# A change to a kernel

A Trainium2 kernel in raw Bass. Each change is traced through the code before it is run; then its result is given, and at the end why.

## The inputs

From the reference program:

~~~python
D_MODEL = 1024
BATCH = 1
SEQ = 1024
DEPTH = 1
DEC_BATCH = 1
DEC_SEQ = 64
PAST_LEN = 1024
CHUNK = 64
NORM_EPS = 1e-6
LOG_FLOOR = 1e-30
HG_HEADS = 4
HG_DK = 128
HG_DV = 128
HG_KW = HG_HEADS * HG_DK
HG_W = HG_HEADS * HG_DV
GLA_HEADS = 4
GLA_DK = 64
GLA_DV = 128
GLA_KW = GLA_HEADS * GLA_DK
GLA_W = GLA_HEADS * GLA_DV
GLA_GATE_RANK = 16
GLA_GATE_NORM = 16.0
IN_SPLITS = (HG_KW, HG_KW, HG_W, HG_W, GLA_KW, GLA_KW, GLA_W, GLA_W, GLA_GATE_RANK, D_MODEL, D_MODEL)
IN_COLS = sum(IN_SPLITS)
N_GROUPS = 4
EXPERTS_PER_GROUP = 8
N_EXPERTS = N_GROUPS * EXPERTS_PER_GROUP
TOPK_IN_GROUP = 2
D_EXPERT = 512
MOE_BLOCK = 128
kernel_name = 'hybrid_hgrn2_gla_hmoe_stream_step'
_drawn_inputs = setup_inputs
def setup_inputs(seed: int = 0) -> dict:
    key = jax.random.key(seed)
    ks = jax.random.split(key, 32)
    f32 = jnp.float32
    def nrm(k, shape, scale):
        return jax.random.normal(k, shape, f32) * scale
    D = D_MODEL
    return {
        'x_prompt': nrm(ks[0], (BATCH, SEQ, D), 1.0),
        'x_sample': nrm(ks[1], (DEC_BATCH, DEC_SEQ, D), 1.0),
        'c_prompt': nrm(ks[2], (BATCH, D), 1.0),
        'c_sample': nrm(ks[3], (DEC_BATCH, D), 1.0),
        'state_hgrn': nrm(ks[4], (DEPTH, DEC_BATCH, HG_HEADS, HG_DK, HG_DV), 0.5),
        'state_gla': nrm(ks[5], (DEPTH, DEC_BATCH, GLA_HEADS, GLA_DK, GLA_DV), 2.0),
        'w_ada': nrm(ks[6], (DEPTH, D, 6 * D), 0.5 * D ** -0.5),
        'b_ada': nrm(ks[7], (DEPTH, 6 * D), 0.02),
        'norm_mix': 1.0 + nrm(ks[8], (DEPTH, D), 0.02),
        'norm_ffn': 1.0 + nrm(ks[9], (DEPTH, D), 0.02),
        'w_in': nrm(ks[10], (DEPTH, D, IN_COLS), D ** -0.5),
        'hg_lb': nrm(ks[11], (DEPTH, HG_KW), 0.5),
        'hg_onorm': 1.0 + nrm(ks[12], (DEPTH, HG_DV), 0.02),
        'w_gk2': nrm(ks[13], (DEPTH, GLA_GATE_RANK, GLA_KW), GLA_GATE_RANK ** -0.5),
        'b_gk': nrm(ks[14], (DEPTH, GLA_KW), 0.1),
        'gla_onorm': 1.0 + nrm(ks[15], (DEPTH, GLA_DV), 0.02),
        'w_br_a': nrm(ks[16], (DEPTH, HG_W, D), HG_W ** -0.5),
        'w_br_b': nrm(ks[17], (DEPTH, GLA_W, D), GLA_W ** -0.5),
        'w_out': nrm(ks[18], (DEPTH, D, D), D ** -0.5),
        'w_rg': nrm(ks[19], (DEPTH, D, N_GROUPS), D ** -0.5),
        'b_rg': nrm(ks[20], (DEPTH, N_GROUPS), 0.01),
        'w_re': nrm(ks[21], (DEPTH, D, N_EXPERTS), D ** -0.5),
        'b_re': nrm(ks[22], (DEPTH, N_EXPERTS), 0.01),
        'w_e_gate': nrm(ks[23], (DEPTH, N_EXPERTS, D, D_EXPERT), D ** -0.5),
        'w_e_up': nrm(ks[24], (DEPTH, N_EXPERTS, D, D_EXPERT), D ** -0.5),
        'w_e_down': nrm(ks[25], (DEPTH, N_EXPERTS, D_EXPERT, D), D_EXPERT ** -0.5),
        'norm_final': 1.0 + nrm(ks[26], (D,), 0.02),
    }
def setup_inputs(seed=0):
    import zlib
    import numpy as np
    out = dict(_drawn_inputs(seed))
    spreads = {}
    factors = {'state_hgrn': 8.0,
     'norm_ffn': 5.388,
     'hg_onorm': 8.0,
     'gla_onorm': 8.0,
     'b_rg': 8.0,
     'b_re': 8.0,
     'norm_final': 2.776}
    for name, (base, spread) in spreads.items():
        noise = np.random.default_rng([zlib.crc32(name.encode()), seed]).standard_normal(out[name].shape)
        drawn = base * np.exp(spread * noise) if base else spread * noise
        out[name] = __import__('jax').numpy.asarray(drawn.astype(out[name].dtype))
    for name, factor in factors.items():
        out[name] = (out[name] * factor).astype(out[name].dtype)
    return out
~~~

## The kernel

This version passes the check below. Parts that the changes do not touch are left out, as marked.

~~~python
from contextlib import ExitStack
from dataclasses import dataclass
from typing import Callable
import numpy as np
import concourse.bass as bass
from concourse import mybir
F32 = mybir.dt.float32
F32R = mybir.dt.float32r
BF16 = mybir.dt.bfloat16
I32 = mybir.dt.int32
U32 = mybir.dt.uint32
ALU = mybir.AluOpType
ACT = mybir.ActivationFunctionType
AX = mybir.AxisListType
P = 128
D = 1024
KD = D // P
T_PROMPT = 1024
T_SAMPLE = 64
T = T_PROMPT + T_SAMPLE
NT = T_PROMPT // P
TILES = [(i * P, P) for i in range(NT)] + [(T_PROMPT, T_SAMPLE)]
COLS = [(0, 364), (364, 364), (728, 360)]
DV = 128
HG_HEADS, HG_DK = 4, 128
GLA_HEADS, GLA_DK, RANK = 4, 64, 16
# ... lines 27 to 43 left out
def reach(eng, sem, n):
    if n > 0:
        eng.wait_ge(sem, n)
class Stage:
    def __init__(self, nc, name):
        self.nc, self.name, self.ctx, self.sems, self.soft, self.starts = nc, name, ExitStack(), [], [], {}
# ... lines 50 to 57 left out
    def over(self, name, other, start, shape, dtype=F32):
        return self.nc.alloc_sbuf_tensor_at(f"{self.name}_{name}", shape, dtype, offset=self.starts[other] + start)
    def psum(self, name, shape, dtype=F32):
        return self.ctx.enter_context(self.nc.psum_tensor(f"{self.name}_psum_{name}", shape, dtype))
    def sem(self, name):
        s = self.nc.alloc_semaphore(f"{self.name}_{name}")
        self.sems.append(s)
# ... lines 65 to 73 left out
    def clear(self):
        self.nc.clear_and_free_semaphores(self.sems + self.soft)
        self.nc.all_engine_barrier()
def raise_to_start(sp, stage):
    for s in stage.sems:
# ... lines 79 to 81 left out
    nc.tensor.matmul(out, lhs[0], rhs[1], start=False, stop=False)
    return nc.tensor.matmul(out, lhs[1], rhs[0], start=False, stop=stop)
@dataclass
# ... lines 85 to 99 stand in the diff
def condition(nc, a, s, h, h_hi, h_lo, ident, eps, spaces):
# ... lines 101 to 120 stand in the diff
    place = {j: i for i, j in enumerate(ORDER)}
    rows_zero, mod_zero, ident_ready, zeroed = s.sem("rows_zero"), s.sem("mod_zero"), s.sem("ident_ready"), s.sem("zeroed")
    eps_ready, small_in, bias_in = s.sem("eps_ready"), s.sem("small_in"), s.sem("bias_in")
    ada_in = [s.sem(f"ada_in{j}") for j in range(FIRST)]
    x_in = [s.sem(f"rows_in{t}") for t in range(NT + 1)]
    c_act, c_dve, c_turned, c_ready = s.sem("c_act"), s.sem("c_dve"), s.sem("c_turned"), s.sem("c_ready")
    ada_done, ada_kept = s.sem("ada_done"), s.sem("ada_kept")
    mod_turned, affine_ready = s.sem("mod_turned"), s.sem("affine_ready")
    sumsq, rstd_act, rstd_dve = s.sem("sumsq"), s.sem("rstd_act"), s.sem("rstd_dve")
    x_normed, x_turned, turned_act, turned_dve = s.sem("x_normed"), s.sem("x_turned"), s.sem("turned_act"), s.sem("turned_dve")
    h_full, hi_done, lo_done = s.sem("h_full"), s.sem("hi_done"), s.sem("lo_done")
    w_ada = a["w_ada"].rearrange("l (k p) c -> p (l k) c", p=P)
    bias = a["b_ada"].rearrange("l (j r c) -> l j r c", r=4, c=P)
    def rows_of(t):
        t0, n = TILES[t]
        return (a["x_prompt"][0, t0:t0 + n, :] if t < NT else a["x_sample"][0]), n
# ... lines 137 to 141 left out
    def loads(sp):
# ... lines 143 to 148 left out
        load_rows(sp, 2)
        load_rows(sp, 3)
        sp.wait_ge(mod_zero, 1)
# ... lines 152 to 157 stand in the diff
        load_ada(sp, 1)
        load_ada(sp, 3)
    def set_up(pool):
        nc.gpsimd.memset(ident[:], 0.0).then_inc(zeroed, 1)
        nc.gpsimd.memset(eps[:, :], EPS).then_inc(eps_ready, 1)
        nc.gpsimd.memset(stat[:, :, :], 1.0).then_inc(rows_zero, 1)
        pool.wait_ge(zeroed, 1)
# ... lines 165 to 173 stand in the diff
        if t == 0:
            act.wait_ge(rows_zero, 1)
        if t >= 2:
            act.wait_ge(sumsq, t - 1)
        nc.scalar.activation(junk[t % 2][0:n, :], x[t][0:n, :], ACT.Square, scale=float(D) ** -0.5,
                             accum_out=stat[0:n, 0, t:t + 1]).then_inc(sumsq, 1)
    def root(act, i):
        ta, tb = GROUPS[i]
        act.wait_ge(sumsq, tb)
        nc.scalar.activation(stat[:, 1, ta:tb], stat[:, 0, ta:tb], ACT.Ln, bias=eps[:, :]).then_inc(rstd_act, 1)
        act.wait_ge(rstd_act, 2 * i + 1)
        nc.scalar.activation(stat[:, 2, ta:tb], stat[:, 1, ta:tb], ACT.Exp, scale=-0.5).then_inc(rstd_act, 1)
    def keep_turned_act(act, t):
        t0, n = TILES[t]
        act.wait_ge(x_turned, t + 1)
        nc.scalar.activation(xT[:, 0:KD // 2, t0:t0 + n], p_x[t % 2][:, 0:KD // 2, 0:n], ACT.Copy).then_inc(turned_act, 1)
    def normalise(act):
# ... lines 191 to 193 left out
        nc.scalar.activation(c_tmp[:, :], c_tmp[:, :], ACT.Exp, scale=-1.0).then_inc(c_act, 1)
        act.wait_ge(c_act, 2)
        nc.scalar.activation(c_tmp[:, :], c_tmp[:, :], ACT.Ln, bias=1.0).then_inc(c_act, 1)
# ... lines 197 to 224 stand in the diff
        q = [stat[:, j, ta:tb] for j in range(6)]
        dve.wait_ge(rstd_act, 2 * i + 2)
# ... lines 227 to 232 left out
    def scale_rows(dve, t):
        n = TILES[t][1]
        if t >= NXN:
            dve.wait_ge(x_turned, t - NXN + 1)
        nc.vector.tensor_scalar(xn[t % NXN][0:n, :], x[t][0:n, :], stat[0:n, 5, t:t + 1], None, ALU.mult).then_inc(x_normed, 1)
    def keep_turned_dve(dve, t):
        t0, n = TILES[t]
        dve.wait_ge(x_turned, t + 1)
        nc.vector.tensor_copy(xT[:, KD // 2:KD, t0:t0 + n], p_x[t % 2][:, KD // 2:KD, 0:n]).then_inc(turned_dve, 1)
    def keep_ada(dve, j):
        dve.wait_ge(ada_done, place[j] + 1)
        if j == ORDER[0]:
            dve.wait_ge(bias_in, 64)
        for r in range(4):
            rr = slice(32 * r, 32 * r + 2)
            m = nc.vector.tensor_tensor(mod[rr, j, :], p_ada[place[j] % 2][rr, :], mod[rr, j, :], ALU.add)
        m.then_inc(ada_kept, 1)
    def set_affine(dve, half):
        dve.wait_ge(mod_turned, half + 1)
        ks = slice(half * (KD // 2), (half + 1) * (KD // 2))
        turned = p_turn[:, 2 * half:2 * half + 2, :].rearrange("p j (r g) -> p j r g", r=4)[:, :, :, 0:2]
        nc.vector.tensor_copy(shift[:, ks, :], turned[:, 0])
        nc.vector.scalar_tensor_tensor(out=scale[:, ks, :], in0=turned[:, 1], scalar=1.0,
                                       in1=norm_cols[:, ks].unsqueeze(2).broadcast_to([P, KD // 2, 2]),
                                       op0=ALU.add, op1=ALU.mult).then_inc(affine_ready, 1)
    def prepare(dve):
        V = nc.vector
        dve.wait_ge(c_act, 3)
        V.scalar_tensor_tensor(out=c_tmp[:, :], in0=small[0:2 * KD, :], scalar=0.0, in1=c_tmp[:, :],
                               op0=ALU.min, op1=ALU.subtract).then_inc(c_dve, 1)
# ... lines 263 to 265 left out
        V.tensor_copy(c_cols[:, :, :], p_small[:, 0:2 * KD].rearrange("p (g k) -> p k g", g=2)).then_inc(c_ready, 1)
        V.tensor_copy(norm_cols[:, :], p_small[:, 2 * KD:3 * KD]).then_inc(c_ready, 1)
        dve.wait_ge(c_ready, 2)
        newton(dve, 0)
# ... lines 270 to 294 stand in the diff
            pe.wait_ge(ada_kept, place[j] - 1)
        for k in range(KD):
            for r in range(4):
                m = nc.tensor.matmul(p_ada[place[j] % 2][32 * r:32 * r + 2, :], c_cols[:, k, :],
                                     w[j][:, k, r * P:(r + 1) * P], start=(k == 0), stop=(k == KD - 1))
        m.then_inc(ada_done, 1)
    def turn_mod(pe, half):
        pe.wait_ge(ada_kept, 2 * half + 2)
# ... lines 303 to 333 stand in the diff
    SUB = [2 if kind == "gla" else 1 for kind, _ in UNITS]
    NS = [(NT + 1) * n for n in SUB]
# ... lines 336 to 343 left out
    def column(u, name):
        kind, i = UNITS[u]
        if kind == "hg":
            return {"z": Z_HG, "q": Q_HG, "v0": V_HG, "g0": G_HG, "x0": GATE_A + i * P, "x1": GATE_A + i * P + P}[name] + i * P
        base = {"q": Q_GLA, "k": K_GLA, "v0": V_GLA + i * P, "v1": V_GLA + P + i * P, "g0": G_GLA + i * P, "g1": G_GLA + P + i * P}
        base.update({f"x{n}": GATE_B + n * P + 3 * i * P for n in range(4)})
        return base[name] + i * P
# ... lines 351 to 371 left out
    loads = [b for b, c in order if c == 0 and b[1] != "logit"]
# ... lines 373 to 378 left out
    with Stage(nc, "x") as s:
        ones, mean, filled_in = s.sb("ones", [P, P]), s.sb("mean", [P, P]), s.sem("filled_in")
        w = s.sb("w", [P, 2, KD, P])
        w_hi, w_lo = s.sb("w_hi", [P, 2, KD, P], F32R), s.sb("w_lo", [P, 2, KD, P], F32R)
# ... lines 383 to 389 left out
        lr_w, lr = s.sb("lr_w", [P, KD, RANK]), s.sb("lr", [RANK, T])
        lr_hi, lr_lo = s.sb("lr_hi", [P, KD, RANK], F32R), s.sb("lr_lo", [P, KD, RANK], F32R)
# ... lines 392 to 394 left out
        q, b, ke, qe = s.sb("q", [P, T]), s.sb("b", [P, T]), s.sb("ke", [P, T]), s.sb("qe", [P, T])
        v, g = [v0, s.sb("v1", [P, T])], [g0, s.sb("g1", [P, T])]
        lev = s.sb("lev", [P, NL, T])
        s.sb("rest", [P, 64])
        late_mod = s.sb("late_mod", [P, KD, P])
        spaces = {"c_cols": s.sb("c_cols", [P, KD, 2]), "scale": s.sb("scale", [P, KD, 2]), "shift": s.sb("shift", [P, KD, 2]),
                  "stat": s.sb("stat", [P, 6, NT + 1]), "norm_cols": s.sb("norm_cols", [P, KD])}
        late = [s.over(f"late_{name}", name, 0, [P, 2, 512]) for name in ("v1", "g1", "lr")]
        land = h.over("land", "lo", 0, [P, KD, T])
        gates = [(v[1], g[1])] + [(t1, tg) if i % 2 else (x[0], x[1]) for i in range(1, KD)]
        p_proj, p_sc = s.psum("proj", [P, 2, 512]), s.psum("sc", [P, 2, 512])
        p_tok, p_o, p_u = s.psum("tok", [P, 512]), s.psum("o", [P, 2, 512]), s.psum("u", [P, 512])
        lr_in, lr_split, lr_done, lr_kept = s.sem("lr_in"), s.sem("lr_split"), s.sem("lr_done"), s.sem("lr_kept")
        w_in = [s.sem(f"w_in{i}") for i in range(2)]
        w_hi_done, w_lo_done = s.sem("w_hi_done"), s.sem("w_lo_done")
        proj_done, proj_kept = s.sem("proj_done"), s.sem("proj_kept")
# ... lines 411 to 427 left out
            s.sem("a_done"), s.sem("b_done_m"), s.sem("a_gated"), s.sem("b_gated"), s.sem("piece_done"))
        m_hi_done, m_lo_done = s.sem("m_hi_done"), s.sem("m_lo_done")
# ... lines 430 to 438 stand in the diff
        late_bias_rows = a["b_ada"].rearrange("l (j r c) -> l j r c", r=4, c=P)
        mod_rows = mod_d.rearrange("g (j r c) -> g j r c", r=4, c=P)
        LATE_FIRST, LATE_CHUNKS = 2 * D // 512, {3: (0, 3), 4: (3, 6), 5: (6, 8)}
        late_at = {}
        for u_, (ja, jb) in LATE_CHUNKS.items():
            points = [(u_, name, c) for name in middle(u_)[:3] for c in range(NC)]
            for i_, p in enumerate(range(4 * ja, 4 * jb)):
                late_at.setdefault(points[len(points) * i_ // (4 * (jb - ja))], []).append(p)
        w_cols = a["w_in"].rearrange("l (k p) c -> p (l k) c", p=P)
        w_branch = [a[name].rearrange("l (k p) c -> p (l k) c", p=P) for name in ("w_br_a", "w_br_b")]
        w_out = a["w_out"].rearrange("l (k p) c -> p (l k) c", p=P)
        NB, LAST, MIX_ROWS = KD // 2, HG_HEADS - 1, [4, 5, 6, 7, 0, 1, 2]
        bank_a, bank_b = [p_sc[:, 0], p_sc[:, 1], p_o[:, 1]], [p_proj[:, 0], p_proj[:, 1], p_o[:, 0]]
# ... lines 452 to 454 left out
        def out_landed(u, sub):
            return 16 * (sum(1 for n in SUB[:u] if n > sub))
# ... lines 457 to 472 stand in the diff
                    for r in range(4):
                        sp.dma_start(late_mod[32 * r:32 * r + 2], late_bias_rows[:, LATE_FIRST:, r, :].partition_broadcast(2)).then_inc(late_bias, 16)
                for p in [p for c in range(NC) for p in late_at.get((*loads[n - 1], c), ())] if n else ():
                    if p == 0:
                        sp.wait_ge(o_out[1], out_landed(NU, 1))
                        sp.wait_ge(proj_done, place[(1, "logit"), NC - 1] + 1)
# ... lines 479 to 482 left out
            def branch_weights(i):
                n = len(loads) + i
                sp.wait_ge(w_lo_done, n - 1)
                for half in range(2):
                    sp.dma_start(w[:, n % 2, half * NB:(half + 1) * NB], w_branch[half][:, :, i * P:(i + 1) * P]).then_inc(w_in[n % 2], 16)
            def gate_rows(i):
                for half in range(2):
                    sp.dma_start(gates[i][half][:, :], gate_d[i + half * KD]).then_inc(gate_in[i % 2], 16)
# ... lines 491 to 499 left out
            sp.wait_ge(proj_done, len(order))
            sp.wait_ge(o_out[0], out_landed(NU - 1, 0))
            for n, row in enumerate(MIX_ROWS):
                sp.dma_start(land[:, row, :], mix_d[row]).then_inc(land_in[n // NB], 16)
# ... lines 504 to 509 left out
            for i in range(3, KD):
# ... lines 511 to 517 left out
                if i >= 4:
                    sp.dma_start(ahead["w"][:, i - 4, :], w_out[:, i - 4, :]).then_inc(ahead["w_in"][i - 4], 16)
            sp.wait_ge(late_out, 64)
        @block.gpsimd
        def _(pool):
# ... lines 523 to 540 stand in the diff
                if i < 2:
                    pool.wait_ge(proj_done, place[loads[n - 2], NC - 1] + 1)
                else:
# ... lines 544 to 547 left out
            for n, row in enumerate(MIX_ROWS):
                pool.wait_ge(land_in[n // NB], 16 * NB if n < NB else 16 * (len(MIX_ROWS) - NB))
                nc.gpsimd.tensor_copy(h_hi[:, row, :], land[:, row, :]).then_inc(mix_hi_done, 1)
# ... lines 551 to 553 left out
        def _(pe):
            def project(u, name, c):
                c0, n = COLS[c]
                e = place[(u, name), c]
                reach(pe, proj_kept, e - 1)
                if name == "logit":
                    i = UNITS[u][1]
                    nc.tensor.matmul(p_proj[:, e % 2, 0:n], gk2[:, i * P:(i + 1) * P], lr[:, c0:c0 + n],
                                     start=True, stop=True).then_inc(proj_done, 1)
                    return
                i = load_no[u, name]
                if c == 0:
                    reach(pe, w_lo_done, i + 1)
                for k_ in range(KD):
                    m = split_matmul(nc, p_proj[:, e % 2, 0:n], (w_hi[:, i % 2, k_, :], w_lo[:, i % 2, k_, :]),
                                     (h_hi[:, k_, c0:c0 + n], h_lo[:, k_, c0:c0 + n]), k_ == 0, k_ == KD - 1)
                m.then_inc(proj_done, 1)
            def late_ada(u, name, c):
                for p in late_at.get((u, name, c), ()):
                    j, q_ = divmod(p, 4)
# ... lines 574 to 582 left out
            def turn(u, i):
                t0, n = TILES[i]
                reach(pe, tok_kept, u * (NT + 1) + i)
                nc.tensor.transpose(p_tok[0:n, 0:P], ke[:, t0:t0 + n], ident[:, :])
                for sub in range(SUB[u]):
                    m = nc.tensor.transpose(p_tok[0:n, (1 + sub) * P:(2 + sub) * P], v[sub][:, t0:t0 + n], ident[:, :])
                m.then_inc(tok_turned, 1)
            def scores(u, j):
                i, sub = divmod(j, SUB[u])
                t0, n = TILES[i]
# ... lines 593 to 605 left out
            def outputs(u, j):
                i, sub = divmod(j, SUB[u])
                t0, n = TILES[i]
# ... lines 609 to 623 left out
                nc.tensor.matmul(p_u[ch, 0:DV], tok[0:n, i % 2, 0, ch], vt[0:n, :], start=True, stop=True).then_inc(u_done, 1)
            def mean_square(u, sub, c):
# ... lines 626 to 628 left out
                nc.tensor.matmul(p_tok[:, 0:n], mean[:, :], t1[:, c0:c0 + n], start=True, stop=True).then_inc(ms_done, 1)
            def last_square(c):
# ... lines 631 to 637 left out
                nc.tensor.matmul((p_u if c == 1 else p_tok)[:, 0:n], mean[:, :], t1[:, c0:c0 + n], start=True, stop=True).then_inc(ms_done, 1)
            def branch_product(i, row, c, out, start, stop):
                c0, n = COLS[c]
                slot = (len(loads) + i) % 2
                return split_matmul(nc, out[:, 0:n], (w_hi[:, slot, row, :], w_lo[:, slot, row, :]),
                                    (h_hi[:, row, c0:c0 + n], h_lo[:, row, c0:c0 + n]), start, stop)
            def branch_b(i, c):
                pe.wait_ge(w_lo_done, len(loads) + i + 1)
# ... lines 646 to 651 left out
                for row in range(NB, KD):
                    if i == 0 and c == 0:
                        pe.wait_ge(mix_lo_done, row - NB + 1)
                    m = branch_product(i, row, c, bank_b[c], row == NB, row == KD - 1)
                m.then_inc(b_done_m, 1)
            def branch_a(i, c, rows):
# ... lines 658 to 662 left out
                for row in rows:
                    if i == 0 and c == 0 and row != LAST:
                        pe.wait_ge(mix_lo_done, NB + row + 1)
                    if i == 0 and row == LAST:
                        pe.wait_ge(last_lo, c + 1)
# ... lines 668 to 710 stand in the diff
            for u in range(NU):
                for n_, name in enumerate(middle(u)):
# ... lines 713 to 728 left out
                turn(u, 0)
                for j in range(NS[u]):
                    if j + 1 < NS[u]:
                        if (j + 1) % SUB[u] == 0:
                            turn(u, (j + 1) // SUB[u])
# ... lines 734 to 754 left out
        def _(act):
            nc.scalar.preload_act_table_set("natural_log_exp_and_others")
            def keep(u, name, c):
# ... lines 758 to 771 left out
                if name == "logit":
                    i = UNITS[u][1]
                    nc.scalar.activation(dst[:, c0:c0 + n], bank[:, 0:n], ACT.Identity, bias=b_gk[:, i:i + 1]).then_inc(proj_kept, 1)
                elif name == "q" and not HG[u]:
                    nc.scalar.activation(dst[:, c0:c0 + n], bank[:, 0:n], ACT.Copy, scale=float(GLA_DK) ** -0.5).then_inc(proj_kept, 1)
# ... lines 777 to 811 left out
            def ends(u):
# ... lines 813 to 816 left out
                nc.scalar.activation(qe[:, :], b[:, :], ACT.Exp).then_inc(eb_done, 1)
                nc.scalar.activation(eb_last[:, u % 2, 0:NT], b[:, P - 1:T_PROMPT:P], ACT.Exp).then_inc(eb_done, 1)
                nc.scalar.activation(eb_last[:, u % 2, NT:NT + 1], b[:, T - 1:T], ACT.Exp).then_inc(eb_done, 1)
# ... lines 820 to 849 left out
            def keep_output(u, j):
                i, sub = divmod(j, SUB[u])
                t0, n = TILES[i]
                reach(act, o_done, J0[u] + j + 1)
                nc.scalar.activation(v[sub][:, t0:t0 + n], p_o[:, j % 2, 0:n], ACT.Copy).then_inc(o_kept, 1)
            def keep_tok(u, i):
                t0, n = TILES[i]
                reach(act, tok_turned, u * (NT + 1) + i + 1)
                reach(act, u_done, J0[u] + (i - 1) * SUB[u])
                nc.scalar.activation(tok[0:n, i % 2, 0:1 + SUB[u], :], p_tok[0:n, 0:(1 + SUB[u]) * P].rearrange("p (a c) -> p a c", c=P),
                                     ACT.Copy).then_inc(tok_kept, 1)
            def square(u, sub):
                reach(act, o_kept, J0[u + 1])
                reach(act, b_done, (NT + 1) * min(u + 2, NU))
                reach(act, o_scaled, H0[u] + sub)
                nc.scalar.activation(t1[:, :], v[sub][:, :], ACT.Square).then_inc(o_sq, 1)
            def rstd_part(u, sub, c):
                c0, n = COLS[c]
                reach(act, ms_done, (H0[u] + sub) * NC + c + 1)
                nc.scalar.activation(t1[:, c0:c0 + n], p_tok[:, 0:n], ACT.Ln, bias=eps[:, :]).then_inc(rstd_ln, 1)
            def rstd(u, sub):
                reach(act, rstd_ln, (H0[u] + sub + 1) * NC)
                nc.scalar.activation(t1[:, :], t1[:, :], ACT.Exp, scale=-0.5).then_inc(rstd_done, 1)
# ... lines 873 to 876 left out
            def states_out(u):
                kind, i = UNITS[u]
                prompt, sample = outs[kind]
                for dst, slot, last in ((prompt, 0, NT), (sample, 3, NT + 1)):
# ... lines 881 to 888 stand in the diff
                nc.scalar.activation(lr[:, c0:c0 + n], low, ACT.Copy).then_inc(lr_kept, 1)
            act.wait_ge(lr_in, 48)
# ... lines 891 to 895 left out
            for u in range(NU):
# ... lines 897 to 900 left out
                if u:
                    square(u - 1, 0)
# ... lines 903 to 1037 left out
        def _(dve):
# ... lines 1039 to 1127 left out
            def advance(u, j):
# ... lines 1129 to 1136 left out
                V.scalar_tensor_tensor(out=state[:, to, :], in0=state[:, of, :], scalar=eb_last[:, u % 2, i:i + 1],
                                       in1=p_u[:, 0:DV], op0=ALU.mult, op1=ALU.add).then_inc(state_ready, 1)
            low_no = 0
            def next_low():
# ... lines 1141 to 1145 left out
                V.tensor_tensor(w_lo[:, n % 2], w[:, n % 2], w_hi[:, n % 2].bitcast(F32), ALU.subtract).then_inc(w_lo_done, 1)
                low_no += 1
            def mix_low(n):
                row = MIX_ROWS[n]
                dve.wait_ge(mix_hi_done, n + 1)
                V.tensor_tensor(h_lo[:, row, :], land[:, row, :], h_hi[:, row, :].bitcast(F32), ALU.subtract).then_inc(mix_lo_done, 1)
# ... lines 1152 to 1162 left out
            def last_low(c):
                c0, n = COLS[c]
                dve.wait_ge(last_hi, c + 1)
                V.tensor_tensor(h_lo[:, LAST, c0:c0 + n], v[0][:, c0:c0 + n], h_hi[:, LAST, c0:c0 + n].bitcast(F32),
                                ALU.subtract).then_inc(last_lo, 1)
            def gate_b(i, c):
                c0, n = COLS[c]
                dve.wait_ge(b_done_m, i * NC + c + 1)
                V.tensor_tensor(merged[:, i, c0:c0 + n], gates[i][1][:, c0:c0 + n], bank_b[c][:, 0:n], ALU.mult).then_inc(b_gated, 1)
            def gate_a(i, c):
                c0, n = COLS[c]
# ... lines 1174 to 1178 left out
            def merged_low(i, c0, n):
                dve.wait_ge(m_hi_done, i + 1 if n == T else i + 1 + [x for x, _ in COLS].index(c0))
                V.tensor_tensor(m_lo[:, i, c0:c0 + n], merged[:, i, c0:c0 + n], m_hi[:, i, c0:c0 + n].bitcast(F32),
                                ALU.subtract).then_inc(m_lo_done, 1)
            def keep_late(u):
# ... lines 1184 to 1186 left out
                for j in range(ja, jb):
                    at = (1 + j - ja) * P
                    for r in range(4):
                        rr = slice(32 * r, 32 * r + 2)
                        m = V.tensor_tensor(late_mod[rr, j, :], p_u[rr, at:at + P], late_mod[rr, j, :], ALU.add)
# ... lines 1192 to 1206 stand in the diff
            dve.wait_ge(sc_zero, 1)
            decay_log(0)
# ... lines 1209 to 1321 left out
def out_router(nc, a, mod_d, x2_d, h2_d, m_hi, m_lo, ident, consts, route, early, ahead):
    NTT = NT + 1
    eid, pos, wts, m_all = route["eid"], route["pos"], route["wts"], route["m_all"]
    with Stage(nc, "o") as s:
        w = ahead["w"]
        w_hi, w_lo = s.sb("w_hi", [P, KD, D], F32R), s.sb("w_lo", [P, KD, D], F32R)
# ... lines 1328 to 1339 left out
        w_in = ahead["w_in"]
        x_in, x2_out, h2_out = ([s.sem(f"{name}{i}") for i in range(2)] for name in ("x_in", "x2_out", "h2_out"))
        w_hi_done, w_lo_done = s.sem("w_hi_done"), s.sem("w_lo_done")
        rows_in, rows_scaled, small_in, ready = s.sem("rows_in"), s.sem("rows_scaled"), s.sem("small_in"), s.sem("ready")
        m_done, m_gated, x2_ready, sumsq, rstd_act, rstd_dve = (
# ... lines 1345 to 1366 left out
        def x_rows(t):
            t0, n = TILES[t]
            return (a["x_prompt"][0, t0:t0 + n, :] if t < NT else a["x_sample"][0]), n
        @block.sync
        def _(sp):
# ... lines 1372 to 1387 left out
            def store(t):
                t0, n = TILES[t]
# ... lines 1390 to 1400 left out
            def weights(i):
                part, e, half = weight_order()[i]
# ... lines 1403 to 1602 left out
        def _(pe):
            def project(t, half):
                t0, n = TILES[t]
# ... lines 1606 to 1613 left out
            def turn(t):
                n = TILES[t][1]
                reach(pe, h2_ready, t + 1)
                if t:
                    reach(pe, hT_ready, t)
                for k in range(KD):
                    m = nc.tensor.transpose(p_h[:, k, 0:n], h2[0:n, t % 2, k * P:(k + 1) * P], ident[0:n, 0:n])
                m.then_inc(h2_turned, 1)
# ... lines 1622 to 1682 left out
F = 512
# ... lines 1684 to 1701 left out
def experts(nc, a, mod_d, x2_d, outs, consts, route, table_d, h2_d, y_d, ident, early):
    N, KF, HALF = CAP, F // P, 512
    order = weight_order()
    place = {m: i for i, m in enumerate(order)}
    with Stage(nc, "e") as s:
        w, w_in = early["w"], early["w_in"]
# ... lines 1708 to 1715 left out
        p_x, p_y = s.psum("x", [P, KD, N]), s.psum("y", [P, D])
        p_g, p_u, p_h = s.psum("g", [P, F]), s.psum("u", [P, F]), s.psum("h", [P, KF, N])
        p_c = s.psum("c", [P, 512])
        NTT = NT + 1
        NK = 2 * NTT
# ... lines 1721 to 1726 left out
        first, base, slot, over = (s.sb(x, [P, NK]) for x in ("first", "base", "slot", "over"))
        dest = s.sb("dest", [P, NK], I32)
        before, owner = s.sb("before", [1, NOVER, NE]), s.sb("owner", [1, NOVER])
# ... lines 1730 to 1735 left out
        hi_done, lo_done = ({m: s.sem(f"{m}_{x}_done") for m in "gud"} for x in ("hi", "lo"))
        x_turned, x_hi_done, x_lo_done = s.sem("x_turned"), s.sem("x_hi_done"), s.sem("x_lo_done")
# ... lines 1738 to 1764 left out
        y1, junk = s.over("y1", "d_lo", 0, [P, 3, D]), s.over("junk", "d_lo", 12 * D, [P, D])
# ... lines 1766 to 1772 left out
        y_scaled, y_summed, y_gated, x3_ready, sumsq, rstd_act, rstd_dve, out_ready, out_done = (
# ... lines 1774 to 1786 left out
        def _(sp):
# ... lines 1788 to 1816 left out
            for t in range(NTT):
                t0, n = TILES[t]
                sp.dma_start(ys[0:n, t], y_rows[t0:t0 + n]).then_inc(y_in[t], 16)
            for t in range(NTT):
                t0, n = TILES[t]
# ... lines 1822 to 1907 left out
        def _(act):
# ... lines 1909 to 1974 left out
            def square(t):
                n = TILES[t][1]
                act.wait_ge(x3_ready, t + 1)
                if t:
                    act.wait_ge(sumsq, t)
                nc.scalar.activation(junk[0:n, :], x3[t][0:n], ACT.Square, scale=float(D) ** -0.5,
                                     accum_out=stat[0:n, 0, t:t + 1]).then_inc(sumsq, 1)
            def root(i):
                ta, tb = GROUPS[i]
                n = TILES[ta][1]
                act.wait_ge(sumsq, tb)
                nc.scalar.activation(stat[0:n, 1, ta:tb], stat[0:n, 0, ta:tb], ACT.Ln, bias=consts["eps"][0:n, :]).then_inc(rstd_act, 1)
                act.wait_ge(rstd_act, 2 * i + 1)
                nc.scalar.activation(stat[0:n, 2, ta:tb], stat[0:n, 1, ta:tb], ACT.Exp, scale=-0.5).then_inc(rstd_act, 1)
# ... lines 1989 to 2224 left out
def program(nc, a, outs, scratch):
    with Stage(nc, "all") as s:
        ident = s.sb("ident", [P, P])
# ... lines 2228 to 2244 left out
                 "w_in": [wo.sem(f"w_in{i}") for i in range(4)]}
        with Stage(nc, "h") as h:
            h_hi = h.sb("hi", [P, KD, T], F32R)
            h_lo = h.sb("lo", [P, KD, T], F32R)
# ... lines 2249 to 2285 left out
~~~

## The check

Each version is built for the chip and then run in the instruction-level simulator with its race detector on. The run must end, and the outputs must be finite and agree with the reference within bounds. A version can fail by a data race, a semaphore race, a deadlock, NaN or inf, wrong values, a read of memory that it has not written, or a refusal by the build. The simulator fills memory that was never written with NaN and refuses most reads of bytes that still belong to an earlier tile.

## Change 1, to the kernel above

~~~diff
--- before.py
+++ after.py
@@ -85,15 +85,17 @@
 class Conditioning:
     loads: Callable
     more_loads: Callable
+    last_rows: Callable
+    full_rows: Callable
     set_up: Callable
     round_channels: Callable
     normalise: Callable
-    affine: Callable
     prepare: Callable
     keep_ada: Callable
     set_affine: Callable
     low_channels: Callable
     turn_rows: Callable
+    turn: Callable
     ada: Callable
     turn_mod: Callable
     sems: list
@@ -101,20 +103,23 @@
     AC = 512
     FIRST = 2 * D // AC
     GROUPS = [(0, 3), (3, 6), (6, NT + 1)]
-    NXN = 4
+    NXN, NHF, HK = 3, 6, KD // 2
+    THIRDS = [[(c0, min(c0 + n, T_PROMPT) - c0, 0)] + ([(T_PROMPT, c0 + n - T_PROMPT, 1)] if c0 + n > T_PROMPT else []) for c0, n in COLS]
+    PIECES = [(half * HK + k, c) for half in range(2) for c in range(len(COLS)) for k in range(HK)]
+    TILES_OF = [-(-(c0 + n) // P) for c0, n in COLS]
     w = [s.over(f"ada{j}", "k0", 16384 * i, [P, KD, AC]) for i, j in enumerate((0, 2, 1, 3))]
     w = [w[0], w[2], w[1], w[3]]
     x = [s.over(f"rows{t}", "t1", 4096 * t, [P, D]) for t in range(NT)] + [s.over("rows_last", "lr", 0, [P, D])]
     small = s.over("small", "t1", 4096 * NT, [3 * KD, P])
     c_tmp = s.over("c_tmp", "t1", 4096 * NT + 512, [2 * KD, P])
     mod = s.over("mod", "t1", 4096 * NT + 1024, [P, FIRST, P])
-    xn = [h.over(f"xn{i}", "hi", 4096 * i, [P, D]) for i in range(NXN)]
-    junk = [h.over(f"junk{i}", "hi", 4096 * (NXN + i), [P, D]) for i in range(2)]
+    xn = [h.over(f"xn{i}", "hi", 4 * HK * T + 4096 * i, [P, D]) for i in range(NXN)]
+    junk = [h.over("junk0", "hi", 4 * HK * T + 4096 * NXN, [P, D]), s.over("junk1", "w_lo", 4096, [P, D])]
     xT = h.over("xT", "lo", 0, [P, KD, T])
-    hf = [s.over(f"hf_{name}", name, 0, [P, T]) for name in ("ke", "qe", "v1")]
+    hf = [s.over(f"hf_{name}{i}", name, 2 * T * i, [P, T // 2]) for name in ("ke", "qe", "v1") for i in range(2)]
     c_cols, stat, scale, shift = spaces["c_cols"], spaces["stat"], spaces["scale"], spaces["shift"]
     norm_cols = spaces["norm_cols"]
-    p_x = [spaces["p_proj"][:, :, :].rearrange("p a (k n) -> p (a k) n", n=P), spaces["p_sc"][:, :, :].rearrange("p a (k n) -> p (a k) n", n=P)]
+    p_x = [spaces[x][:, :, :].rearrange("p a (k n) -> p (a k) n", n=P) for x in ("p_sc", "p_o")]
     p_small, p_turn = spaces["p_tok"][:, 0:P], spaces["p_u"][:, :].rearrange("p (j n) -> p j n", n=P)
     p_ada = [spaces["p_tok"][:, P:2 * P], spaces["p_tok"][:, 2 * P:3 * P]]
     ORDER = [0, 2, 1, 3]
@@ -152,6 +157,7 @@
         for r in range(4):
             sp.dma_start(mod[32 * r:32 * r + 2], bias[:, 0:FIRST, r, :].partition_broadcast(2)).then_inc(bias_in, 16)
         load_ada(sp, 2)
+    def last_rows(sp):
         for t in range(4, NT + 1):
             load_rows(sp, t)
     def more_loads(sp):
@@ -165,9 +171,14 @@
         nc.gpsimd.affine_select(out=ident[:], in_=ident[:], compare_op=ALU.not_equal, fill=1.0, base=0,
                                 pattern=[[-1, P]], channel_multiplier=1).then_inc(ident_ready, 1)
         nc.gpsimd.memset(mod[:, :, :], 0.0).then_inc(mod_zero, 1)
-    def round_channels(pool, k):
-        reach(pool, h_full, k + 1)
-        nc.gpsimd.tensor_copy(h_hi[:, k, :], hf[k % 3][:, :]).then_inc(hi_done, 1)
+    def round_channels(pool, i):
+        k, c = PIECES[i]
+        c0, n = COLS[c]
+        reach(pool, h_full, i + 1)
+        if i == len(PIECES) // 2:
+            pool.wait_ge(x_turned, NT + 1)
+            pool.wait_ge(sumsq, NT + 1)
+        nc.gpsimd.tensor_copy(h_hi[:, k, c0:c0 + n], hf[i % NHF][:, 0:n]).then_inc(hi_done, 1)
     def square(act, t):
         n = TILES[t][1]
         act.wait_ge(x_in[t], 16)
@@ -197,28 +208,40 @@
         act.wait_ge(c_dve, 1)
         nc.scalar.activation(c_tmp[:, :], c_tmp[:, :], ACT.Exp).then_inc(c_act, 1)
         act.wait_ge(eps_ready, 1)
-        for t in range(NT + 1):
+        for t in range(3):
             square(act, t)
-            if t >= 3:
-                keep_turned_act(act, t - 3) if t % 3 != 2 else None
-            if t % 3 == 2:
-                root(act, t // 3)
-                if t >= 3:
-                    keep_turned_act(act, t - 3)
-        for t in range(NT - 2, NT + 1):
+        root(act, 0)
+        square(act, 3)
+        for t in range(3):
             keep_turned_act(act, t)
-    def affine(act, k):
-        act.wait_ge(affine_ready, k // (KD // 2) + 1)
-        if k == 0:
-            act.wait_ge(turned_act, NT + 1)
-        if k == KD // 2:
-            act.wait_ge(turned_dve, NT + 1)
-        if k >= 3:
-            act.wait_ge(lo_done, k - 2)
-        for g, (t0, n) in enumerate(((0, T_PROMPT), (T_PROMPT, T_SAMPLE))):
-            m = nc.scalar.activation(hf[k % 3][:, t0:t0 + n], xT[:, k, t0:t0 + n], ACT.Identity,
-                                     scale=scale[:, k, g:g + 1], bias=shift[:, k, g:g + 1])
-        m.then_inc(h_full, 1)
+        square(act, 4)
+        square(act, 5)
+        root(act, 1)
+        square(act, 6)
+        affine(act, 0)
+        keep_turned_act(act, 3)
+        square(act, 7)
+        square(act, 8)
+        root(act, 2)
+        keep_turned_act(act, 4)
+        keep_turned_act(act, 5)
+        affine(act, 1)
+        for t in range(6, NT + 1):
+            keep_turned_act(act, t)
+        for part in range(2, 2 * len(COLS)):
+            affine(act, part)
+    def affine(act, part):
+        half, c = divmod(part, len(COLS))
+        act.wait_ge(affine_ready, half + 1)
+        act.wait_ge(turned_dve if half else turned_act, TILES_OF[c])
+        for i in range(part * HK, (part + 1) * HK):
+            k = PIECES[i][0]
+            if i >= NHF:
+                act.wait_ge(lo_done, i - NHF + 1)
+            for t0, n, g in THIRDS[c]:
+                m = nc.scalar.activation(hf[i % NHF][:, t0 - COLS[c][0]:t0 - COLS[c][0] + n], xT[:, k, t0:t0 + n], ACT.Identity,
+                                         scale=scale[:, k, g:g + 1], bias=shift[:, k, g:g + 1])
+            m.then_inc(h_full, 1)
     def newton(dve, i):
         V = nc.vector
         ta, tb = GROUPS[i]
@@ -270,25 +293,43 @@
         for t in range(3):
             scale_rows(dve, t)
         keep_ada(dve, 0)
-        keep_turned_dve(dve, 0)
-        keep_turned_dve(dve, 1)
+        for t in range(3):
+            keep_turned_dve(dve, t)
+        keep_ada(dve, 2)
+        set_affine(dve, 0)
         newton(dve, 1)
-        scale_rows(dve, 3)
-        keep_turned_dve(dve, 2)
-        scale_rows(dve, 4)
-        scale_rows(dve, 5)
-        keep_ada(dve, 2)
+        for t in range(3, 6):
+            scale_rows(dve, t)
+    def full_rows(dve):
         keep_turned_dve(dve, 3)
-        set_affine(dve, 0)
+        low_channels(dve, 0)
+        low_channels(dve, 1)
         keep_turned_dve(dve, 4)
+        low_channels(dve, 2)
+        low_channels(dve, 3)
+        keep_turned_dve(dve, 5)
         newton(dve, 2)
-        for t in range(6, NT + 1):
-            scale_rows(dve, t)
-            keep_turned_dve(dve, t - 1)
-        keep_turned_dve(dve, NT)
-    def low_channels(dve, k):
-        reach(dve, hi_done, k + 1)
-        nc.vector.tensor_tensor(h_lo[:, k, :], hf[k % 3][:, :], h_hi[:, k, :].bitcast(F32), ALU.subtract).then_inc(lo_done, 1)
+        scale_rows(dve, 6)
+        scale_rows(dve, 7)
+        low_channels(dve, 4)
+        low_channels(dve, 5)
+        keep_turned_dve(dve, 6)
+        scale_rows(dve, 8)
+        low_channels(dve, 6)
+        low_channels(dve, 7)
+        keep_turned_dve(dve, 7)
+        keep_turned_dve(dve, 8)
+        for i in range(2 * HK, 3 * HK):
+            low_channels(dve, i)
+        keep_ada(dve, 1)
+        keep_ada(dve, 3)
+        set_affine(dve, 1)
+    def low_channels(dve, i):
+        k, c = PIECES[i]
+        c0, n = COLS[c]
+        reach(dve, hi_done, i + 1)
+        nc.vector.tensor_tensor(h_lo[:, k, c0:c0 + n], hf[i % NHF][:, 0:n], h_hi[:, k, c0:c0 + n].bitcast(F32),
+                                ALU.subtract).then_inc(lo_done, 1)
     def ada(pe, j):
         pe.wait_ge(ada_in[j], 16)
         if place[j] >= 2:
@@ -303,31 +344,31 @@
         for i in range(2):
             m = nc.tensor.transpose(p_turn[:, 2 * half + i, :], mod[:, ORDER[2 * half + i], :], ident[:, :])
         m.then_inc(mod_turned, 1)
+    def turn(pe, t):
+        n = TILES[t][1]
+        pe.wait_ge(x_normed, t + 1)
+        if t >= 2:
+            pe.wait_ge(turned_act, t - 1)
+            pe.wait_ge(turned_dve, t - 1)
+        for k in range(KD):
+            m = nc.tensor.transpose(p_x[t % 2][:, k, 0:n], xn[t % NXN][0:n, k * P:(k + 1) * P], ident[0:n, 0:n])
+        m.then_inc(x_turned, 1)
     def turn_rows(pe):
-        def turn(t):
-            n = TILES[t][1]
-            pe.wait_ge(x_normed, t + 1)
-            if t >= 2:
-                pe.wait_ge(turned_act, t - 1)
-                pe.wait_ge(turned_dve, t - 1)
-            for k in range(KD):
-                m = nc.tensor.transpose(p_x[t % 2][:, k, 0:n], xn[t % NXN][0:n, k * P:(k + 1) * P], ident[0:n, 0:n])
-            m.then_inc(x_turned, 1)
         pe.wait_ge(ident_ready, 1)
         pe.wait_ge(small_in, 48)
         pe.wait_ge(c_dve, 2)
         nc.tensor.transpose(p_small[:, 0:3 * KD], small[:, :], ident[0:3 * KD, 0:3 * KD]).then_inc(c_turned, 1)
         pe.wait_ge(c_ready, 2)
         ada(pe, 0)
-        for t in range(4):
-            turn(t)
+        for t in range(3):
+            turn(pe, t)
         ada(pe, 2)
         turn_mod(pe, 0)
-        for t in range(4, NT + 1):
-            turn(t)
-    return Conditioning(loads=loads, more_loads=more_loads, set_up=set_up, round_channels=round_channels, normalise=normalise,
-                        affine=affine, prepare=prepare, keep_ada=keep_ada, set_affine=set_affine, low_channels=low_channels,
-                        turn_rows=turn_rows, ada=ada, turn_mod=turn_mod, sems=[turned_act, turned_dve, lo_done, eps_ready])
+        turn(pe, 3)
+        turn(pe, 4)
+    return Conditioning(loads=loads, more_loads=more_loads, last_rows=last_rows, full_rows=full_rows, set_up=set_up, round_channels=round_channels, normalise=normalise,
+                        prepare=prepare, keep_ada=keep_ada, set_affine=set_affine, low_channels=low_channels,
+                        turn_rows=turn_rows, turn=turn, ada=ada, turn_mod=turn_mod, sems=[turned_act, turned_dve, lo_done, sumsq])
 def mixers(nc, a, h, h_hi, h_lo, m_hi, m_lo, merged, ident, mod_d, mix_d, gate_d, outs, consts, ahead):
     UNITS = [("gla", 0), ("gla", 1), ("hg", 0), ("hg", 1), ("hg", 2), ("hg", 3)]
     NU, NC = len(UNITS), len(COLS)
@@ -430,9 +471,9 @@
         late_in, late_bias, late_done, late_kept, late_out = (
             [s.sem(f"late_in{i}") for i in range(3)], s.sem("late_bias"), s.sem("late_done"), s.sem("late_kept"), s.sem("late_out"))
         consts_in = s.sem("consts_in")
-        spaces.update(p_proj=p_proj, p_sc=p_sc, p_tok=p_tok, p_u=p_u)
+        spaces.update(p_o=p_o, p_sc=p_sc, p_tok=p_tok, p_u=p_u)
         cond = condition(nc, a, s, h, h_hi, h_lo, ident, eps, spaces)
-        turned_act, turned_dve, chan_low, eps_ready = cond.sems
+        turned_act, turned_dve, chan_low, squares = cond.sems
         c_cols = spaces["c_cols"]
         block = s.block()
         w_ada = a["w_ada"].rearrange("l (k p) c -> p (l k) c", p=P)
@@ -457,16 +498,19 @@
         @block.sync
         def _(sp):
             cond.loads(sp)
+            col = column(*loads[0])
+            sp.dma_start(w[:, 0], w_cols[:, :, col:col + P]).then_inc(w_in[0], 16)
+            cond.last_rows(sp)
             sp.dma_start(lr_w[:, :, :], w_cols[:, :, LR:LR + RANK]).then_inc(lr_in, 16)
             sp.dma_start(gk2[:, :], a["w_gk2"][0]).then_inc(lr_in, 16)
             sp.dma_start(b_gk[:, :], a["b_gk"].rearrange("l (u p) -> p (l u)", p=P), allow_slow_non_contiguous=True).then_inc(lr_in, 16)
-            for n, (u, name) in enumerate(loads):
+            cond.more_loads(sp)
+            for n, (u, name) in list(enumerate(loads))[1:]:
                 col = column(u, name)
                 if n >= 2:
                     reach(sp, w_lo_done, n - 1)
                 sp.dma_start(w[:, n % 2], w_cols[:, :, col:col + P]).then_inc(w_in[n % 2], 16)
                 if n == 1:
-                    cond.more_loads(sp)
                     sp.dma_start(consts["shapes"], a["shapes"][:, 0:NMASK + P + 4 * (NT + 1)]).then_inc(consts_in, 16)
                     sp.dma_start(consts["onorm_hg"], a["hg_onorm"].rearrange("l v -> v l")).then_inc(consts_in, 16)
                     sp.dma_start(consts["onorm_gla"], a["gla_onorm"].rearrange("l v -> v l")).then_inc(consts_in, 16)
@@ -523,18 +567,22 @@
             cond.set_up(pool)
             nc.gpsimd.memset(ones[:, :], 1.0).then_inc(filled_in, 1)
             nc.gpsimd.memset(mean[:, :], 1.0 / P).then_inc(filled_in, 1)
-            pool.wait_ge(lr_in, 48)
-            nc.gpsimd.tensor_copy(lr_hi[:, :, :], lr_w[:, :, :]).then_inc(lr_split, 1)
-            pool.wait_ge(lr_split, 1)
-            nc.gpsimd.tensor_tensor(lr_lo[:, :, :], lr_w[:, :, :], lr_hi[:, :, :].bitcast(F32), ALU.subtract).then_inc(lr_split, 1)
             for n in range(len(loads)):
                 reach(pool, w_in[n % 2], 16 * (n // 2 + 1))
                 if n >= 2:
                     reach(pool, proj_done, place[loads[n - 2], NC - 1] + 1)
                 nc.gpsimd.tensor_copy(w_hi[:, n % 2], w[:, n % 2]).then_inc(w_hi_done, 1)
+                if n == 0:
+                    for i in range(NC * NB):
+                        cond.round_channels(pool, i)
+                        if i == 2 * NB - 1:
+                            pool.wait_ge(lr_in, 48)
+                            nc.gpsimd.tensor_copy(lr_hi[:, :, :], lr_w[:, :, :]).then_inc(lr_split, 1)
+                            pool.wait_ge(lr_split, 1)
+                            nc.gpsimd.tensor_tensor(lr_lo[:, :, :], lr_w[:, :, :], lr_hi[:, :, :].bitcast(F32), ALU.subtract).then_inc(lr_split, 1)
                 if n == 1:
-                    for k_ in range(KD):
-                        cond.round_channels(pool, k_)
+                    for i in range(NC * NB, 2 * NC * NB):
+                        cond.round_channels(pool, i)
             def branch_high(i):
                 n = len(loads) + i
                 pool.wait_ge(w_in[n % 2], 16 * (len(loads) // 2 + 2 * (i // 2 + 1)))
@@ -668,43 +716,48 @@
                     m = branch_product(i, row, c, bank_a[c], row == 0, row == LAST)
                 if row == LAST:
                     m.then_inc(a_done, 1)
-            def first_block(k_):
-                pe.wait_ge(chan_low, k_ + 1)
-                if k_ == 0:
-                    pe.wait_ge(w_lo_done, 1)
-                for c, (c0, n) in enumerate(COLS):
-                    out = p_proj[:, c, 0:n] if c < 2 else p_sc[:, 0, 0:n]
+            def first_block(half, c):
+                c0, n = COLS[c]
+                out = p_proj[:, c, 0:n] if c < 2 else p_sc[:, 0, 0:n]
+                for i in range(NB):
+                    k_ = half * NB + i
+                    pe.wait_ge(chan_low, (half * NC + c) * NB + i + 1)
                     m = split_matmul(nc, out, (w_hi[:, 0, k_, :], w_lo[:, 0, k_, :]),
                                      (h_hi[:, k_, c0:c0 + n], h_lo[:, k_, c0:c0 + n]), k_ == 0, k_ == KD - 1)
-                    if k_ == KD - 1:
-                        m.then_inc(proj_done, 1)
-            def low_rank(k_):
-                pe.wait_ge(chan_low, k_ + 1)
-                if k_ == 0:
-                    pe.wait_ge(lr_split, 2)
-                for c, (c0, n) in enumerate(COLS):
-                    out = p_sc[0:RANK, 1, 0:n] if c == 0 else p_o[0:RANK, c - 1, 0:n]
+                if half:
+                    m.then_inc(proj_done, 1)
+            def low_rank(half, c):
+                c0, n = COLS[c]
+                out = p_sc[0:RANK, 1, 0:n] if c == 0 else p_o[0:RANK, c - 1, 0:n]
+                pe.wait_ge(chan_low, (half * NC + c + 1) * NB)
+                for k_ in range(half * NB, half * NB + NB):
                     m = split_matmul(nc, out, (lr_hi[:, k_, :], lr_lo[:, k_, :]),
                                      (h_hi[:, k_, c0:c0 + n], h_lo[:, k_, c0:c0 + n]), k_ == 0, k_ == KD - 1)
-                    if k_ == KD - 1:
-                        m.then_inc(lr_done, 1)
+                if half:
+                    m.then_inc(lr_done, 1)
             cond.turn_rows(pe)
-            pe.wait_ge(filled_in, 2)
+            pe.wait_ge(w_lo_done, 1)
+            first_block(0, 0)
+            cond.turn(pe, 5)
+            cond.turn(pe, 6)
+            first_block(0, 1)
+            cond.turn(pe, 7)
+            cond.turn(pe, 8)
             pe.wait_ge(turned_act, NT + 1)
             pe.wait_ge(turned_dve, NT + 1)
-            first_block(0)
-            first_block(1)
+            pe.wait_ge(lr_split, 2)
+            low_rank(0, 0)
+            low_rank(0, 1)
+            first_block(0, 2)
             cond.ada(pe, 1)
-            first_block(2)
-            low_rank(0)
+            low_rank(0, 2)
             cond.ada(pe, 3)
-            first_block(3)
             cond.turn_mod(pe, 1)
-            for k_ in range(1, KD // 2):
-                low_rank(k_)
-            for k_ in range(KD // 2, KD):
-                low_rank(k_)
-                first_block(k_)
+            for c in range(NC):
+                first_block(1, c)
+            for c in range(NC):
+                low_rank(1, c)
+            pe.wait_ge(filled_in, 2)
             reach(pe, lr_kept, NC)
             for c in range(NC):
                 project(0, "logit", c)
@@ -881,8 +934,6 @@
                     reach(act, state_ready, u * (NT + 1) + last)
                     act.dma_start(dst[i * P:(i + 1) * P, :], state[:, slot, :]).then_inc(state_out, 16)
             cond.normalise(act)
-            for k_ in range(KD):
-                cond.affine(act, k_)
             for c, (c0, n) in enumerate(COLS):
                 reach(act, lr_done, c + 1)
                 low = p_sc[0:RANK, 1, 0:n] if c == 0 else p_o[0:RANK, c - 1, 0:n]
@@ -1192,15 +1243,11 @@
                 m.then_inc(late_kept, 1)
             cond.prepare(dve)
             next_low()
+            cond.full_rows(dve)
+            dve.wait_ge(squares, NT + 1)
             next_low()
-            for k_ in range(KD):
-                if k_ == 2:
-                    cond.keep_ada(dve, 1)
-                if k_ == 3:
-                    cond.keep_ada(dve, 3)
-                if k_ == KD // 2:
-                    cond.set_affine(dve, 1)
-                cond.low_channels(dve, k_)
+            for i in range(NC * NB, 2 * NC * NB):
+                cond.low_channels(dve, i)
             dve.wait_ge(filled_in, 2)
             dve.wait_ge(consts_in, 48)
             V.memset(sc[:, :, :], 0.0).then_inc(sc_zero, 1)
~~~

### Trace

1. Hunks, in the diff's order.
 - `Conditioning` gains `last_rows`, `full_rows` and `turn`, and drops `affine`.
 - Spaces: `NXN` goes from 4 to 3. `xn` and `junk0` move to the upper half of `hi`, and `junk1` to `w_lo` byte 4096. `hf` becomes six half buffers over ke, qe and v1. `p_x` moves from `p_proj`/`p_sc` to `p_sc`/`p_o`.
 - Loads: `last_rows` is split off. The first `w_in` load and `more_loads` come earlier.
 - `round_channels`, `affine` and `low_channels` work on 24 pieces (4 channels × 3 column ranges × 2 halves).
 - ACT, DVE and PE orders are rewritten, and `turn` is hoisted.
 - mixers: `cond.sems` hands over `sumsq` in place of `eps_ready`. `first_block` and `low_rank` take (half, c). Pool interleaves, and the second `next_low` waits for `squares`.

2. Sizes of the moved buffers. `hi` holds 8·1088·4 = 34816 bytes per partition, so its upper half starts at 17408. Three `xn` take 12288 and `junk0` 4096, ending at 33792, inside it. `w_lo` is 2·8·128·4 = 8192 bytes, so `junk1` is exactly slot 1. An `hf` piece has room for 544 elements, pairs start at 0 and 2176 bytes, and the widest piece is 364. All fit.

3. Is `h_hi` written over a live `xn`? Pieces 0 to 11 have k 0..3, bytes below 17408. Piece 12 is the first with k=4, and there `pool.wait_ge(x_turned, NT + 1)` and `pool.wait_ge(sumsq, NT + 1)` cover the last transpose and the last junk write. The `w_lo` slot 1 write is held by `dve.wait_ge(squares, NT + 1)`; the earlier `next_low` touches slot 0 only.

4. Is `h_lo` written over live `xT`, which shares its layout? Piece 0 writes [0, 0:364]. Its affine read has ended, because lo waits for hi and hi for `h_full`. Tile 2 also holds columns 364 to 383; these are untouched until piece 4. `TILES_OF` is ceil(364/128)=3, ceil(728/128)=6, ceil(1088/128)=9, so the affine of each range waits for every tile it reads. ACT keeps k 0..3 and DVE k 4..7, and the wait chooses `turned_act` or `turned_dve` by half. `THIRDS[2]` is (728,296,0),(1024,64,1), landing at 0..295 and 296..359 of `hf`.

5. `hf` reuse: piece 6 waits lo_done 1, piece 23 waits 18. Both `hi` and `lo` of the old piece are then finished.

6. `hf` now exists while rows 6 to 8 are live. Do ke, qe or v1 share bytes with `rows` or the ada weights? The layout lines of t1 and k0 are left out. `mod`, at the end of the t1 overlay, already lived beside `hf` before. Ada 0 and 2 are spent before `affine_ready` 1, on which affine(0) waits. `rows_last` is over `lr`, a separate buffer, written only after `lr_done`. No printed line shows an overlap.

7. First trips for deadlock. ACT squares 0..2, root 0, square 3, keeps 0..2. PE does ada 0 and turns 0..2; turn 2 needs turned 1 on both, given by the first keeps. DVE scales 0..2, keeps ada 0, keeps rows 0..2, then ada 2, whose product PE issues after turn 2. `turn_mod(0)` needs ada_kept 2, then `set_affine(0)`. Newton 1 needs root 1, which needs squares 3 to 5; ACT gets there after keeps 0..2. Scale 5 needs x_turned 3. All are met.

8. Middle trip. PE turns 3 and 4, then `first_block(0,0)` needs chan_low 4. DVE does keep 3, low 0, 1, keep 4, low 2, 3 before keep 5, and affine(0) depends on none of turns 5 to 8. Turn 5 needs turned_act 4: ACT keeps row 3 after affine(0). Newton 2 needs squares 7 and 8, which ACT issues before keeps 4 and 5. Scale 6 and 7 need x_turned 4 and 5. Turn 6 needs x_normed 7. Low 4..7 need affine(1), which needs turned_act 6 and lo_done 1 and 2. `first_block(0,1)` gets chan_low 8 after scale 8, and turns 7 and 8 follow. No cycle.

9. Last trip. Affine(2) needs turned_act 9 and lo_done 3..6. Pool reaches pieces 8..11 after the `lr` split, whose loads SP has issued. PE then runs `first_block(0,2)` at chan_low 12, ada(1), low_rank, ada(3) and turn_mod(1) at ada_kept 4. DVE gives keeps 1 and 3 and `set_affine(1)`. Pool's `w_hi` 1 frees `next_low` 1, and pieces 12..23 flow to chan_low 24. It ends.

10. PSUM. Turns write `p_sc` and `p_o`, while `first_block(0,0)` and `(0,1)` use `p_proj` alone. `low_rank(0,0)`, `(0,1)` and `first_block(0,2)` enter `p_sc`/`p_o` after `turned_act` and `turned_dve` reach 9. Each of the six accumulation groups has its own bank, and no other start enters those banks between halves. ACT reads bank 0 of `p_x` and DVE bank 1.

11. `p_tok` holds both `p_ada` halves in one bank. Ada(2) against `keep_ada(0)`: turn 2 waits turned_dve 1, which comes after that keep. Ada(3) against `keep_ada(1)`: ada(3) waits only ada_kept 2 and `low_rank(0,2)` waits chan_low 12, whereas DVE does `keep_ada(1)` after low 11. Before, chan_low 3 followed `keep_ada(1)`, so an order existed; it is now gone. The bytes differ (columns 128:256 read, 256:384 written), but the Trainium skill's PSUM page says two engines on one bank and quadrant at once collide.

12. Does that overlap occur? Between ada(1) and ada(3) PE has twelve matmuls of 360 columns, at the page's cold N/1.2 about 3.6 µs. DVE, idle after low 11, needs four adds of 128 columns from PSUM, about 1 µs. The read should end first, yet only time separates them.

13. `eps_ready` leaves `cond.sems`. ACT still waits for it in `normalise`; no printed mixers line uses the name. The `filled_in` wait of PE moves later, still ahead of the logits.

14. Weighing: buffers, counts and orders close. The riskiest access is ada(3) writing bank `p_tok` beside `keep_ada(1)`, kept apart by the length of `low_rank(0,2)` and not by a wait. A bank check by order alone would report it. The forecast is a pass, with a bank conflict as the chief alternative.

Verdict before the run: it passes the check (chance of passing: 66 in 100).

### Result

The version failed with a data race.

~~~text
PsumBankConflict: PSUM bank conflict (core 0): DVE READ(x_psum_tok) and the earlier PE WRITE(x_psum_tok) both use PSUM bank 4, partitions 0-31, and nothing orders them: the earlier instruction is PE instruction #244 and engine DVE is only synchronized with PE instructions through #231.
Prior Instruction I-873 :  PE Matmult wait:S[x_ada_kept]>=2 out=[dt.float32@x_psum_tok_set+256:[[512, 2], [1, 128]]] in=[dt.float32@x_ada3_60_set:[[4096, 128], [1, 128]], dt.float32@x_c_cols_set:[[16, 128], [1, 2]]] start_tensor_calc=True stop_tensor_calc=False tile_size=(128, 32) tile_position=(0, 0) 
Current Instruction I-8697 : DVE TensorTensor wait:S[x_ada_done]>=3 out=[dt.float32@x_mod_72_set+128:[[512, 2], [1, 128]]] in=[dt.float32@x_psum_tok_set+128:[[512, 2], [1, 128]], dt.float32@x_mod_72_set+128:[[512, 2], [1, 128]]] op=AluOpType.add 
~~~

## Trying a fix

Step 11 found it: PE #244 is `ada(3)` writing `x_psum_tok+256` after `ada_kept>=2`. The DVE add with `ada_done>=3` is `keep_ada(1)` reading +128, synchronized only through #231. `ada` must wait for every earlier keep, `place[j]`, because both `p_ada` halves share bank 4.

~~~diff
--- before.py
+++ after.py
@@ -334,5 +334,5 @@
         pe.wait_ge(ada_in[j], 16)
         if place[j] >= 2:
-            pe.wait_ge(ada_kept, place[j] - 1)
+            pe.wait_ge(ada_kept, place[j])
         for k in range(KD):
             for r in range(4):
~~~

`ada(3)` now waits for `ada_kept` 3, which `keep_ada(1)` gives. That keep needs only `ada(1)` and low pieces 8 to 11, already counted by `chan_low` 12, so no cycle forms. `ada(1)` waits for 2, as `turn_mod(0)` did before it, and `ada(2)` is ordered through turn 2. The remaining risk is a later fault that this one hid, in the second half or in left-out waits. Chance of passing: 84 in 100.

The patched version passed the check.

The run confirms the order: `ada(3)` now waits for `keep_ada(1)`, and no second fault shows in the check; the patched version was not run on a chip. The patch cures the fault. It gives up only the overlap of `ada(3)` with `keep_ada(1)`, which one shared bank does not allow. For `ada(1)` the raised wait adds nothing, since `turn_mod(0)` already waits for that count. The rest of the change stands.

## Why change 1 failed

The rule is the one on the Trainium skill's PSUM page, and the check enforces it: two engines on one bank and quadrant need an order, whatever the columns. Before the change, `first_block(2)` stood between the two products, and its wait on `chan_low` covered the read, because DVE called `keep_ada` for product 1 at `k_ == 2`, ahead of that channel's low part.

On a chip an overlap would raise `PSUM_COLLISION`, as the page states. Twelve matmuls make an overlap unlikely, yet only time separates the pair; not run.

The trace in hindsight. Step 12 went wrong, and step 14 followed it. Step 11 had found the exact pair, and that the old order was gone. Step 12 then asked whether the two overlap in time: "The read should end first, yet only time separates them". The check given names a race detector, so the question was whether a wait orders them. Step 14 wrote "A bank check by order alone would report it" and still forecast a pass, with 66. The twelve matmuls and the columns of steps 11 and 12 recount correctly.

To carry over. When a reordering moves a PSUM access or the wait that used to cover it, recheck every pair of accesses by different engines to one bank and quadrant for a chain of semaphore waits that still orders them. Durations and disjoint columns do not count as an order.
